# A change to a kernel

A Trainium2 kernel in raw Bass. Each change is traced through the code before it is run; then its result is given, and at the end why.

## The inputs

From the reference program:

~~~python
D_MODEL = 1024
BATCH = 1
SEQ = 2048
DEPTH = 1
EXPAND = 2
D_MIX = EXPAND * D_MODEL
D_CONV = D_MIX // 2
D_GMLP = D_MIX - D_CONV
CONV_GROUPS = 8
CONV_GROUP_DIM = D_CONV // CONV_GROUPS
GMLP_HEADS = 8
GMLP_HEAD_DIM = D_GMLP // GMLP_HEADS
CONV_WIDTH = 31
CONV_HALF = CONV_WIDTH // 2
CHUNK = 128
EPS = 1e-6
D_IN = 3 * D_CONV + 3 * D_GMLP
SPLITS = (D_CONV, 2 * D_CONV, 3 * D_CONV, 3 * D_CONV + D_GMLP, 3 * D_CONV + 2 * D_GMLP)
_first_inputs = first_inputs
_narrow_inputs = first_inputs
D_MIX_2 = D_MODEL
HYENA_WIDTH = D_MIX_2 // 2
POOL_WIDTH = D_MIX_2 - HYENA_WIDTH
HYENA_ORDER = 2
N_DIRECTIONS = 2
SHORT_CONV = 3
FILTER_EMB = 33
FILTER_BANDS = (FILTER_EMB - 1) // 2
FILTER_HIDDEN = 64
FAST_DECAY_PCT = 0.3
SLOW_DECAY_PCT = 1.5
DECAY_TARGET = 1e-2
POOL_WINDOWS = (2, 4, 8, 16)
POOL_GROUP = POOL_WIDTH // len(POOL_WINDOWS)
HYENA_IN = (HYENA_ORDER + 1) * HYENA_WIDTH
PROJ_WIDTH = HYENA_IN + HYENA_WIDTH + 2 * POOL_WIDTH
GRID_W = 64
ATT_HEADS = 8
def setup_inputs(seed=0):
    out = dict(first_inputs(seed))
    for name, value in second_inputs(seed + 1).items():
        if name != "x":
            out[name + "_2"] = value
    for name, value in third_inputs(seed + 2).items():
        if name != "x":
            out[name + "_3"] = value
    return out
def setup_inputs(seed=0):
    import zlib
    import numpy as np
    out = dict(_drawn_inputs(seed))
    spreads = {}
    factors = {'b_out_3': 8.0}
    for name, (base, spread) in spreads.items():
        noise = np.random.default_rng([zlib.crc32(name.encode()), seed]).standard_normal(out[name].shape)
        drawn = base * np.exp(spread * noise) if base else spread * noise
        out[name] = __import__('jax').numpy.asarray(drawn.astype(out[name].dtype))
    for name, factor in factors.items():
        out[name] = (out[name] * factor).astype(out[name].dtype)
    return out
~~~

## The kernel

This version passes the check below. Parts that the changes do not touch are left out, as marked.

~~~python
import math
from contextlib import ExitStack
import numpy as np
import concourse.bass as bass
from concourse import mybir
F32 = mybir.dt.float32
F32R = mybir.dt.float32r
ACT = mybir.ActivationFunctionType
ALU = mybir.AluOpType
AXX = mybir.AxisListType.X
S_LEN = 2048
D = 1024
EPS = 1e-6
TWO_PI = 2 * math.pi
# ... lines 15 to 17 left out
class Sig:
    def __init__(self, c, sem, step, n):
        self.c, self.sem, self.step, self.n, self.at = c, sem, step, n, {}
    def up(self, ev):
        self.n[0] += self.step
        if self.c.counting:
            assert ev not in self.at, ev
            self.at[ev] = self.n[0]
        assert self.at[ev] == self.n[0], ev
        return self.sem, self.step
# ... lines 28 to 31 left out
    def end(self):
        return self.sem, max(self.at.values(), default=0)
class Count:
    def wait_ge(self, sem, value):
        return self
    def then_inc(self, sem, value):
        return self
# ... lines 39 to 47 left out
        self.bank, self.before = {}, {}
# ... lines 49 to 53 left out
        self.before[key] = self.held.get(b)
# ... lines 55 to 59 left out
def make_context(nc, ctx, A):
# ... lines 61 to 63 left out
    def sig(name, on=None, step=1):
# ... lines 65 to 70 left out
    def dsig(name, on=None):
        return sig(name, on, 16)
    c.sig, c.dsig = sig, dsig
    c.NF = 52688
    c.pair = ctx.enter_context(nc.sbuf_tensor("pair", [128, 2, 128], mybir.dt.int32))
# ... lines 76 to 85 left out
    def view(name, off, *dims, r=False):
        n = 1
        for d in dims:
            n *= d
        assert off + n <= c.NF, (name, off, dims)
        v = nc.alloc_sbuf_tensor_at(name, [128, n], F32R if r else F32, offset=base + 4 * off, align_bytes=4)[:, :]
        if len(dims) == 2:
            return v.rearrange("p (a b) -> p a b", b=dims[1])
        if len(dims) == 3:
            return v.rearrange("p (a b c) -> p a b c", b=dims[1], c=dims[2])
        return v
    c.view = view
# ... lines 98 to 103 left out
    c.R0 = 1330
# ... lines 105 to 110 left out
    c.Y = nc.dram_tensor("y_tiles", (16, 128, S_LEN), F32, kind="Internal").ap()
    c.GD = nc.dram_tensor("g_tiles", (24, 128, S_LEN), F32, kind="Internal").ap()
    c.const_ld, c.const_ms = dsig("const_ld"), sig("const_ms")
    c.by_act, c.by_dve = sig("bank_read_by_act"), sig("bank_read_by_dve")
# ... lines 115 to 120 left out
    c.row_ld = [dsig(f"row_ld{i}") for i in range(8)]
# ... lines 122 to 124 left out
def take_bank(e, c, key, banks=None):
    banks = banks or c.banks
    p = banks.take(key)
    before = banks.before[key]
    if before is not None:
        e.wait_ge(*emptied(c, before))
    return p
# ... lines 132 to 136 left out
        self.c, self.blk, self.ring, self.tiles = c, blk, ring, tiles
        self.raw = c.view(f"wraw_{blk}", off, 2, 1024)
# ... lines 139 to 150 left out
        dram, col = self.tiles[n]
# ... lines 152 to 175 left out
        tb, j = i // 4, (i % 4) * 128
# ... lines 177 to 184 left out
def out_half(e, c, p, KT, yh, yl, WO, h, before=None):
    for k in range(KT):
        if before is not None:
            before(k)
        wh, wl = WO[:, k, h * 512:(h + 1) * 512], WO[:, k, 1024 + h * 512:1024 + (h + 1) * 512]
        e.matmul(p[:, :], yh(k), wh, start=k == 0, stop=False)
        e.matmul(p[:, :], yh(k), wl, start=False, stop=False)
        t = e.matmul(p[:, :], yl(k), wh, start=False, stop=k == KT - 1)
    return t
# ... lines 194 to 260 left out
    L = S_LEN
# ... lines 262 to 268 left out
    tb = np.stack([2048 - n - 32 * i for n in range(32)])
# ... lines 270 to 286 left out
def window_constants():
# ... lines 288 to 296 left out
    same = s // 16 == t // 16
    pair = np.stack([same & (s <= t), same & (s >= t)]).astype(np.int32)
# ... lines 299 to 317 left out
    def col(name):
        t, a, n = cols[name]
        return c.pcol[:, t, a:a + n]
# ... lines 321 to 323 left out
    c.cols, c.col, c.convw = cols, col, convw
def b1_layout(c):
    L = c.b1 = K()
    R0, R2, view, take = c.R0, c.R2, c.view, c.take
    param_cols(c)
    L.ss, L.rstd = view("b1_ss", take(16), 16), view("b1_rstd", take(16), 16)
    L.ms, L.cs = view("b1_ms", take(16), 16), view("b1_cs", take(8), 8)
    L.rows = [view(f"b1_x{i}", R0 + 3 * 8192 + i * 1024, 1024) for i in range(8)] + \
             [view(f"b1_x{8 + i}", R2 + 10240 + i * 1024, 1024) for i in range(8)]
    L.wa = view("w_ada", R0, 6, 8, 512)
# ... lines 334 to 336 left out
    L.W = Stream(c, 1, R2, 4, tiles, lambda n: 2 if n > 40 and n % 2 else 1)
    L.srow = view("ada_row", R2 + 2048, 2048)
    L.grow, L.brow = view("gate_row_sb", R2 + 4096, 1024), view("gate_bias", R2 + 5120, 1024)
    L.tmp = view("ht_tmp", R2 + 6144, 4, 512)
    L.junk = view("b1_junk", R2 + 6144, 1024)
    L.praw = view("par_raw", R2 + 8192, 4, 128)
    o = R2 + 10240
    L.AP = [view("conv_in0", o, 2080), view("conv_in1", o + 2080, 2080)]
    L.CV = view("conv_acc", o + 4160, 2048)
    L.sgt = view("b1_sig", o + 6208, 2, 512)
    L.ost = view("b1_ost", o + 7232, 2, 512)
    L.bst = view("v_stats", take(384), 16, 24)
    L.mv, L.rs = view("v_mv", take(32), 16, 2), view("v_rs", take(16), 16)
    L.s2 = view("x1_ss", take(32), 2, 16)
    L.WO = view("wo1", R0, 16, 2048, r=True)
    L.woraw = view("wo1_raw", R2 + 12288, 4, 1024)
    L.LD = view("o1_ld", R2, 4, 1024)
    L.fg, L.gate = view("final_g", R2 + 4096, 1024), view("gate_b", R2 + 5120, 1024)
    L.BT, L.wsT = view("sg_bias", R2 + 6144, 8, 128), view("w_s_t", R2 + 7168, 8, 128)
    p = [R2 + 8192, R2 + 12288]
    L.yh = [view(f"o1_yh{q}", p[q], 2, 1024, r=True) for q in range(2)]
    L.yl = [view(f"o1_yl{q}", p[q] + 2048, 2, 1024, r=True) for q in range(2)]
    L.sq = [view(f"o1_sq{q}", p[q] + 1024, 1024) for q in range(2)]
    L.red = [view(f"o1_red{q}", p[q] + 3072, 256) for q in range(2)]
    L.mu = [view(f"o1_mu{q}", p[q] + 3328, 128) for q in range(2)]
    L.rsd = [view(f"o1_rsd{q}", p[q] + 3456, 128) for q in range(2)]
    L.X, L.T = view("o1_x", R2 + 16384, 1024), view("o1_t", R2 + 17408, 1024)
    L.GR = c.nc.dram_tensor("gate_row", (1024,), F32, kind="Internal").ap()
    L.VR = c.nc.dram_tensor("v_rows", (S_LEN, D), F32, kind="Internal").ap()
    L.slots, n = [], 0
    for ch in range(8):
        L.slots += [("w", n), ("w", n + 1)]
        for tb in range(4):
# ... lines 370 to 374 left out
        for tb in range(4):
# ... lines 376 to 381 left out
    L.conv, jobs = {}, []
    for at, s in enumerate(L.slots):
        many = {"glu": 4, "a": 4, "gate": 4, "bg": 2, "u": 2, "v": 6, "conv": 62}.get(s[0], 0)
        L.conv[at], jobs = jobs[:many], jobs[many:]
        if s[0] == "conv":
            jobs = [(s[1], h, j) for h in range(2) for j in range(31)]
    L.conv_rest = jobs
    L.ostr, L.sgr, L.sg_user = {}, {}, {}
# ... lines 390 to 397 left out
    L.ost_at = {n: s for s, n in L.ostr.items()}
    sig, dsig = c.sig, c.dsig
    L.par_zero, L.par_ld, L.par_tr = sig("par_zero"), dsig("par_ld"), sig("par_turned")
    L.x_ld = [dsig(f"x_ld{q}") for q in range(4)]
    L.ost_out = [dsig(f"b1_out{q}", L.x_ld[q]) for q in range(2)]
    L.wa_ld = [dsig(f"w_ada_ld{q}") for q in range(2)]
    L.brow_ld = dsig("gate_bias_ld")
    L.stat, L.scaled = sig("b1_row_stats"), sig("b1_rows_scaled")
    L.ada, L.ms_done = sig("ada_done"), sig("ada_shift_scale")
    L.gate_st = dsig("gate_row_st")
    L.pads = sig("conv_pads")
    L.conv_step = sig("conv_step")
    L.cv_out = [dsig(f"conv_out{h}") for h in range(2)]
    L.bn = sig("v_stats_done")
    L.wo_ld = [dsig(f"wo_ld{r}") for r in range(4)]
    L.wo_hi, L.wo_lo_dve, L.wo_lo_pool = sig("wo_hi"), sig("wo_lo_dve"), sig("wo_lo_pool")
    c.wo_ld, c.wo_hi, c.wo_lo_dve, c.wo_lo_pool = L.wo_ld, L.wo_hi, L.wo_lo_dve, L.wo_lo_pool
    L.mv_done, L.o_ld, L.c_ld = sig("v_mean_var"), [dsig(f"o1_ld{q}") for q in range(4)], dsig("o1_const_ld")
    L.o_act, L.o_dve, L.o_pool, L.o_pe = sig("o1_act"), sig("o1_dve"), sig("o1_pool"), sig("o1_pe")
    L.xin, L.x1_st = dsig("o1_x_ld"), dsig("x1_st")
def b1_sp(e, c):
    L, A = c.b1, c.A
# ... lines 420 to 453 left out
    L = c.b1
# ... lines 455 to 458 left out
    L = c.b1
# ... lines 460 to 481 left out
    L = c.b1
# ... lines 483 to 485 left out
    L, A, col = c.b1, c.A, c.col
# ... lines 487 to 504 left out
        e.activation(L.junk, L.rows[i], ACT.Square, accum_out=L.ss[:, i:i + 1]).then_inc(*L.stat.up(("sq", i)))
# ... lines 506 to 510 left out
    for tb in range(4):
# ... lines 512 to 532 left out
        elif s[0] in ("glu", "bg"):
# ... lines 534 to 541 left out
        elif s[0] in ("gate", "v"):
# ... lines 543 to 568 left out
def b1_ost_free(e, c, r):
    L = c.b1
    if r >= 2:
        e.wait_ge(*L.ost_out[r % 2][1, r - 2])
        before = L.ost_at[r - 2]
# ... lines 574 to 576 left out
    L = c.b1
# ... lines 578 to 580 left out
    L, A = c.b1, c.A
# ... lines 582 to 629 left out
        e.activation(L.T, L.X, ACT.Square, accum_out=s).then_inc(*L.o_act.up(("xsq", i)))
# ... lines 631 to 634 left out
        e.activation(L.T, L.X, ACT.Square, accum_out=L.s2[:, 1, i:i + 1]).then_inc(*L.o_act.up(("x1sq", i)))
# ... lines 636 to 638 left out
    L, col = c.b1, c.col
# ... lines 640 to 655 left out
    for tb in range(4):
# ... lines 657 to 718 left out
    L = c.b1
# ... lines 720 to 722 left out
    L = c.b1
# ... lines 724 to 760 left out
        e.scalar_tensor_tensor(rsd, p[:, 128:256], 1.0 / D, rsd, ALU.mult, ALU.subtract).then_inc(*c.by_dve.up(("st", i)))
# ... lines 762 to 799 left out
    L = c.b1
    for tb in range(4):
# ... lines 802 to 835 left out
def b1_pe(e, c):
    L = c.b1
# ... lines 838 to 856 left out
    for tb in range(4):
# ... lines 858 to 910 left out
    for i in range(16):
        q = i % 2
        def before(k):
            if k == 0:
                e.wait_ge(*L.o_dve["l0", i])
            if k == 8:
                e.wait_ge(*L.o_pool["l1", i])
            if i == 0:
                e.wait_ge(*(L.wo_lo_pool if k % 2 else L.wo_lo_dve)[1, k])
# ... lines 920 to 933 left out
    for tb in range(4):
# ... lines 935 to 941 left out
def b2_layout(c):
    L = c.b2 = K()
    R0, R2, view, sig, dsig = c.R0, c.R2, c.view, c.sig, c.dsig
# ... lines 945 to 947 left out
    L.W = Stream(c, 2, R2, 3, [(w_in, q * 128) for q in cols], lambda n: 1)
    o = R2 + 8192
    L.rows = view("b2_rows", o, 8, 1024)
    L.B = [view(f"b2_b{i}", o + 2064 * i, 2064) for i in range(4)]
    L.ost = view("b2_ost", o + 8256, 4, 512)
# ... lines 953 to 981 left out
    B = c.b1
# ... lines 983 to 1093 left out
def b2_dve(e, c):
# ... lines 1095 to 1109 left out
    for s in L.slots:
        if s[0] == "pool":
# ... lines 1112 to 1122 left out
            cur, nxt, lo, hi, d = L.B[2], L.B[3], 1, 2063, 1
            for m in range(g):
# ... lines 1125 to 1127 left out
                cur, nxt, lo, hi, d = nxt, cur, lo + d, hi - d, 2 * d
# ... lines 1129 to 1210 left out
def hy_layout(c):
# ... lines 1212 to 1233 left out
    B = c.b1
# ... lines 1235 to 1416 left out
def hy_dve(e, c):
# ... lines 1418 to 1422 left out
    hi = float(np.float32(6.28125))
    mid = float(np.float32(TWO_PI - 6.28125))
    lo = float(np.float32(TWO_PI - 6.28125 - float(np.float32(TWO_PI - 6.28125))))
# ... lines 1426 to 1696 left out
def o2_pool(e, c):
# ... lines 1698 to 1720 left out
    for i in range(16):
# ... lines 1722 to 1725 left out
        X = L.X[:, i % 2, :]
# ... lines 1727 to 1729 left out
def o2_pe(e, c):
# ... lines 1731 to 1747 left out
    for i in range(16):
        q = i % 2
        def before(k):
            if k == 0:
                e.wait_ge(*L.yl_done[i])
            if i == 0:
                e.wait_ge(*(c.wo_lo_pool if k % 2 else c.wo_lo_dve)[2, k])
        for h in range(2):
            p = take_bank(e, c, ("out", 2, i, h))
            out_half(e, c, p, 8, lambda k: L.yh[q][:, k * 128:(k + 1) * 128], lambda k: L.yl[q][:, k * 128:(k + 1) * 128],
                     L.WO, h, before if h == 0 else None).then_inc(*L.o_pe.up((i, h)))
# ... lines 1759 to 1765 left out
def b3_layout(c):
    L = c.b3 = K()
    view, sig, dsig, R0 = c.view, c.sig, c.dsig, c.R0
# ... lines 1769 to 1776 left out
    L.WO, L.WOraw = view("wo3", R0, 8, 2048, r=True), view("wo3_raw", R0, 8, 2048)
    o = al(2048)
    L.rows, L.QC, L.KC = view("x2_rows_sb", o, 2, 1024), view("chain_q", o, 2, 512), view("chain_kv", o + 1024, 2, 512)
    o = at[0]
    L.OST, L.RQ = view("b3_ost", al(1536), 3, 512), view("rec_q", al(512), 512)
# ... lines 1782 to 1788 stand in the diff
    L.QD, L.KD, L.KE, L.QE = (view(f"rec_{n}", al(m * 256), m, 256) for n, m in (("qd", 2), ("kd", 2), ("ke", 2), ("qe", 4)))
    L.K32 = [view(f"rec_k32_{d}", al(512), 2, 256) for d in range(2)]
# ... lines 1791 to 1793 left out
    L.lb, L.SB = view("o3_shift", o + 1024, 1024), view("chain_s", o + 2048, 8, 128)
# ... lines 1795 to 1808 left out
    def dram(name, *shape):
        return c.nc.dram_tensor(name, shape, F32, kind="Internal").ap()
# ... lines 1811 to 1818 left out
    H, B1, B2 = c.hy, c.b1, c.b2
# ... lines 1820 to 1824 left out
    L.pool0 = sig("b3_zeros", B1.pads)
# ... lines 1826 to 1829 left out
    L.qe_st, L.kv_st, L.o_st = [dsig(f"chain_q_st{i}") for i in range(4)], [dsig(f"chain_kv_st{i}") for i in range(2)], [dsig(f"rec_o_st{i}") for i in range(2)]
    L.vis_ld, L.v_ld = [dsig(f"att_ld{i}", H.b_ld[i]) for i in range(2)], [dsig(f"att_v_ld{i}", H.k_ld[i]) for i in range(2)]
    L.sg_ld, L.y_st = [dsig(f"att_gate_ld{i}", H.b_ld[2 + i]) for i in range(2)], [dsig(f"att_y_st{i}", H.dec_ld[i]) for i in range(2)]
    L.a_pe, L.a_act, L.a_dve, L.b_pe, L.b_dve = sig("att_pe"), sig("att_act"), sig("att_dve"), sig("bias_flipped"), sig("bias_masked")
    L.ch_ld, L.fo_ld = [dsig(f"chain_ld{i}", H.a_ld[i]) for i in range(2)], [dsig(f"fin_ld{i}", s) for i, s in enumerate(H.a_ld[2:4] + H.u_ld[0:2])]
# ... lines 1835 to 1841 stand in the diff
    L.tiles, slots, pre, post = [], [], {}, {}
    def before(s, *step):
        pre.setdefault(s, []).append(step)
    def after(s, *step):
        post.setdefault(s, []).append(step)
    def col(kind, i, column):
        L.tiles.append((kind, i, column))
        slots.append([("col", len(L.tiles) - 1, tb, kind, i)])
    def pair(kind, q, column):
        n = len(L.tiles)
        assert n % 2 == 0
# ... lines 1853 to 1886 stand in the diff
        n = units[0][1]
        last[n] = s
# ... lines 1889 to 1891 left out
    for n in range(144):
        u = slots[last[n]][0]
        L.last_unit[n] = u
        if n >= 4:
            after(last[n - 4], "ld", n)
            before(last[n - 4] + 2, "split", n)
    L.begin = [36 * tb for tb in range(4)]
# ... lines 1899 to 1908 stand in the diff
        if d:
            after(e + 2, "qst", n)
            after(e + 4, "kvst", n)
# ... lines 1912 to 1921 stand in the diff
        L.first_step.setdefault(v, m)
        L.last_step[v] = m
    L.avs = [(v, a) for v, (pr, groups, g0, g1) in enumerate(L.visits) for a in groups]
    def att_at(m, s):
        v, a, j = L.steps[m]
        after(s, "qk", m)
        before(s + 1, "div", m)
        after(s + 1, "turn", m)
        after(s + 2, "val", m)
        if j == 0:
            before(s, "sg", L.avs.index((v, a)))
        if j == 3:
            if where.get(m + 1) == s:
                after(s + 2, "att_o", L.avs.index((v, a)))
            else:
                before(s + 3, "att_o", L.avs.index((v, a)))
    for pr in range(4):
        after(5 + 6 * pr, "bias_ld", pr)
# ... lines 1940 to 1989 stand in the diff
            L.order += [("turn_x", 4 * (s // 36) + j) for j in range(4)]
        if s < 144:
            L.order += slots[s]
            if s + 6 in L.begin:
                L.order += [("row_ld", 4 * ((s + 6) // 36) + j) for j in range(2)]
# ... lines 1995 to 2001 stand in the diff
            L.ostr[u] = len(L.ostr)
    L.put_of = {}
# ... lines 2004 to 2030 left out
def b3_sp(e, c):
# ... lines 2032 to 2035 left out
    def ld(n):
# ... lines 2037 to 2041 left out
    def row_ld(i):
# ... lines 2043 to 2060 left out
    def visit(v):
        pr, groups, g0, g1 = L.visits[v]
# ... lines 2063 to 2122 left out
    for s in L.order:
# ... lines 2124 to 2161 left out
        elif k == "ost":
# ... lines 2163 to 2165 left out
            e.dma_start(L.OD[hd][:, 512 * tb:512 * tb + 512], L.O[:, b % 2, :]).then_inc(*L.o_st[b % 2].up(b))
        elif k == "wo":
            if s[1] == 0:
                e.wait_ge(*L.done[L.last_unit[143]])
            if s[1] >= 4:
                e.wait_ge(*L.wo_hi[s[1] - 4])
            e.dma_start(L.WOraw[:, s[1], 1024:2048], A["w_out_3"][0][s[1] * 128:(s[1] + 1) * 128, :]).then_inc(*L.wo_ld[s[1] % 4].up(("wo", s[1])))
        elif k == "ch_ld":
# ... lines 2174 to 2176 left out
            if n < 2:
                for q in range(4):
                    e.wait_ge(*L.qe_st[q].end())
                for q in range(2):
                    e.wait_ge(*L.kv_st[q].end())
                    e.wait_ge(*L.o_st[q].end())
            else:
                e.wait_ge(*L.ch_pe[n - 2])
                e.wait_ge(*L.ch_dve[n - 2, 0])
            e.dma_start(L.QC[:, n % 2, :], L.QED[hd][:, sl]).then_inc(*L.ch_ld[n % 2].up((n, "q")))
            e.dma_start(L.KC[:, n % 2, :], L.KVD[hd][:, sl]).then_inc(*L.ch_ld[n % 2].up((n, "kv")))
        elif k == "fin_ld":
            n = s[1]
            tb, hd = chain_unit(n)
            sl = slice(512 * tb, 512 * tb + 512)
            if n >= 4:
                e.wait_ge(*L.ry_st[n % 4][n - 4])
            else:
                e.wait_ge(*L.r_pe[63, "out", 1])
            e.dma_start(L.FO[n % 4], L.OD[hd][:, sl]).then_inc(*L.fo_ld[n % 4].up((n, "o")))
            stored((tb, "rg", hd))
            e.dma_start(L.GF[:, n % 4, :], c.GD[16 + hd][:, sl]).then_inc(*L.fo_ld[n % 4].up((n, "gate")))
        elif k == "fin2":
            for n in (s[1] - 1, s[1]):
                tb, hd = chain_unit(n)
                e.wait_ge(*L.fin_d[n, 1])
                e.dma_start(c.Y[4 + hd][:, 512 * tb:512 * tb + 512], L.FO[n % 4]).then_inc(*L.ry_st[n % 4].up(n))
        elif k == "o_const":
            e.wait_ge(*L.r_pe[63, "out", 1])
            for q in range(3):
                e.wait_ge(*L.ost_st[q].end())
# ... lines 2208 to 2234 stand in the diff
    L, b_in = c.b3, c.col("b_in_3")
    for s in b2_done(c):
        e.wait_ge(*s)
    def split(n):
        e.wait_ge(*L.w_ld[n % 4][n])
        e.activation(L.W[:, n % 4, 0:1024], L.Wraw[:, n % 4, 1024:2048], ACT.Copy).then_inc(*L.hi.up(n))
# ... lines 2241 to 2247 left out
    def unit(u):
        n, tb, kind, i = u[1:5]
        if kind == "f":
# ... lines 2251 to 2254 left out
            e.activation(L.FG[:, d, :], L.pb[u][:, :], ACT.Sigmoid, bias=b_in[:, 20 + 4 * d + hd:21 + 4 * d + hd]).then_inc(*c.by_act.up(u))
        elif kind in ("rg", "ag"):
# ... lines 2257 to 2260 left out
            e.activation(L.OST[:, r % 3, :], L.pb[u][:, :], ACT.Silu, bias=b_in[:, b:b + 1]).then_inc(*c.by_act.up(u))
# ... lines 2262 to 2285 left out
    for s in L.order:
# ... lines 2287 to 2305 left out
        elif k == "prod":
# ... lines 2307 to 2310 left out
            e.activation(L.AT[:, n % 2, :], L.ra["prod", n][:, 0:256], ACT.Copy).then_inc(*L.r_act.up((n, "at")))
        elif k == "state":
            n = s[1]
            if L.units[n][2]:
# ... lines 2315 to 2317 left out
                e.activation(L.KVS[:, n % 2, :], L.rb["kv", n][:, 256:512], ACT.Copy).then_inc(*c.by_act.up(("kv", n)))
        elif k == "out":
            n = s[1]
            tb, hd, d, h = L.units[n]
            if d and h:
                b = 4 * tb + hd
                e.wait_ge(*L.r_pe[n, "out", 1])
                if b >= 2:
                    e.wait_ge(*L.o_st[b % 2][b - 2])
                e.activation(L.O[:, b % 2, :], L.ob["o", b][:, :], ACT.Copy).then_inc(*c.by_act.up(("o", b)))
        elif k == "qk":
            m = s[1]
            x, st = L.E[:, m % 4, 0:128 * len(step_bias(L, m)[1])], L.st[:, m % 4, :]
            e.wait_ge(*L.a_dve["max", m])
            e.activation(x, x, ACT.Exp, bias=st[:, 0:1], accum_out=st[:, 1:2]).then_inc(*L.a_act.up(("exp", m)))
        elif k == "turn":
            m = s[1]
            w = 128 * len(step_bias(L, m)[1])
            e.wait_ge(*L.a_pe["turn", m])
# ... lines 2337 to 2347 stand in the diff
            if n >= 2:
                e.wait_ge(*L.fin_d[n - 2, 1])
# ... lines 2350 to 2352 left out
        elif k == "fin2":
            for n in (s[1] - 1, s[1]):
                e.wait_ge(*L.fin_p[n])
                e.activation(L.NF[:, n % 2, :], L.fb["fin", n][:, :], ACT.Ln, scale=1.0 / 128, bias=c.eps).then_inc(*c.by_act.up(("fin", n)))
            for n in (s[1] - 1, s[1]):
                e.wait_ge(*c.by_act["fin", n])
# ... lines 2359 to 2366 stand in the diff
            e.wait_ge(*L.o_dve["mv", i])
            e.activation(v, L.sto[:, i % 2, 13:14], ACT.Ln, bias=L.eps5).then_inc(*L.o_act.up((i, 0)))
            e.wait_ge(*L.o_act[i, 0])
            e.activation(v, v, ACT.Exp, scale=-0.5).then_inc(*L.o_act.up((i, 1)))
def before_hd(tb, hd):
    return (tb, hd - 1) if hd else (tb - 1, 3)
def b3_dve(e, c):
# ... lines 2374 to 2378 left out
    for d, nm in enumerate(("lb_fwd_logits_3", "lb_bwd_logits_3")):
        l, a = c.col(nm), 32 * d
        m, e0, e1, lo = (L.lbv[:, a + 4 * i:a + 4 * i + 4] for i in range(4))
        e.tensor_tensor(m, l[:, 0:4], l[:, 4:8], ALU.max).then_inc(*L.bound_d.up((d, "max")))
        e.wait_ge(*L.bound_d[d, "max"])
        e.tensor_tensor(e0, l[:, 0:4], m, ALU.subtract).then_inc(*L.bound_d.up((d, "sub0")))
        e.tensor_tensor(e1, l[:, 4:8], m, ALU.subtract).then_inc(*L.bound_d.up((d, "sub")))
# ... lines 2386 to 2390 left out
        e.tensor_tensor(lo, e0, m, ALU.mult).then_inc(*L.bound_d.up((d, "lo")))
        e.wait_ge(*L.bound_d[d, "lo"])
        e.tensor_scalar(L.lbv[:, a + 16:a + 20], lo, -1.0, 1.0, ALU.mult, ALU.add).then_inc(*L.bound_d.up((d, "span")))
# ... lines 2394 to 2440 left out
    def element(n):
# ... lines 2442 to 2459 left out
        end = v3(bb, 128)[:, :, 127:128].to_broadcast([128, 2, 128])
# ... lines 2461 to 2469 left out
    def state(n):
# ... lines 2471 to 2485 left out
    def bias(pr):
# ... lines 2487 to 2496 left out
    for s in L.order:
# ... lines 2498 to 2534 left out
        elif k == "qk":
# ... lines 2536 to 2538 left out
            x, st = L.E[:, m % 4, 0:128 * len(gs)], L.st[:, m % 4, :]
            e.wait_ge(*L.a_pe["qk", m])
            if m >= 4:
                e.wait_ge(*L.a_pe["turn", m - 4])
            else:
                e.wait_ge(*L.rd_st[0])
            e.scalar_tensor_tensor(x, L.ab["qk", m][:, 0:128 * len(gs)], 64 ** -0.5, L.BT[:, v % 2, bs], ALU.mult, ALU.add).then_inc(*c.by_dve.up(("qk", m)))
            e.wait_ge(*c.by_dve["qk", m])
            e.tensor_reduce(st[:, 0:1], x, AXX, ALU.max, negate=True).then_inc(*L.a_dve.up(("max", m)))
        elif k == "div":
            m = s[1]
            x, st = L.E[:, m % 4, 0:128 * len(step_bias(L, m)[1])], L.st[:, m % 4, :]
            e.wait_ge(*L.a_act["exp", m])
            e.reciprocal(st[:, 2:3], st[:, 1:2]).then_inc(*L.a_dve.up(("rec", m)))
            e.wait_ge(*L.a_dve["rec", m])
            e.tensor_scalar(x, x, st[:, 2:3], None, ALU.mult).then_inc(*L.a_dve.up(("div", m)))
        elif k == "att_o":
            w = s[1]
            v, a = L.avs[w]
            m = L.first_step[v] + 4 * (a - L.visits[v][1][0]) + 3
            e.wait_ge(*L.a_pe["val", m])
            e.wait_ge(*L.sg_ld[w % 2][w])
            if w >= 2:
                e.wait_ge(*L.y_st[w % 2][w - 2])
# ... lines 2563 to 2573 stand in the diff
            chain_state(e, c, n, tb, hd)
        elif k == "ch_o":
            n = s[1]
            e.wait_ge(*L.ch_pe[n])
            e.wait_ge(*L.fo_ld[n % 4][n, "gate"])
            e.tensor_tensor(L.FO[n % 4], L.FO[n % 4], L.cb["chain", n][:, :], ALU.add).then_inc(*c.by_dve.up(("chain", n)))
        elif k == "fin2":
            for n in (s[1] - 1, s[1]):
                hd, yo = n % 4, L.FO[n % 4]
                e.wait_ge(*L.fin_a[n, "rs"])
# ... lines 2584 to 2609 stand in the diff
    return first_of(at // 4, hd) + at % 4 // 2
def chain_state(e, c, n, tb, hd):
    L = c.b3
    e.wait_ge(*L.ch_ld[n % 2][n, "kv"])
    if n == 0:
        e.wait_ge(*L.r_pe[63, "out", 1])
        for q in L.qe_st:
            e.wait_ge(*q.end())
    for m in range(4):
        j, k = 3 - m, 4 * (n // 4) + m
        to, now, kv = chain_slot(L, hd, k + 1), chain_slot(L, hd, k), L.KC[:, n % 2, (3 - m) * 128:(4 - m) * 128]
        if k == 0:
            e.tensor_copy(to, kv).then_inc(*L.ch_dve.up((n, 1)))
        else:
            e.wait_ge(*state_in(L, n, m))
            e.scalar_tensor_tensor(to, now, L.decb[:, 4 * tb + hd, j:j + 1], kv, ALU.mult, ALU.add).then_inc(*L.ch_dve.up((n, (m + 1) % 4)))
# ... lines 2626 to 2630 left out
def b3_pool(e, c):
# ... lines 2632 to 2638 left out
    def split(n):
        e.wait_ge(*L.hi[n])
        e.tensor_tensor(L.W[:, n % 4, 1024:2048], L.Wraw[:, n % 4, 1024:2048], L.W[:, n % 4, 0:1024], ALU.subtract).then_inc(*L.lo.up(n))
    for n in range(4):
        split(n)
    for s in L.order:
# ... lines 2645 to 2647 left out
        elif k == "el":
            n = s[1]
            k = inputs_of(L, n)[1]
            for lv, (B, x, kd, qs, ks) in enumerate(levels(L, n)):
                e.wait_ge(*L.r_act[n, "k", lv])
                e.tensor_tensor(kd[:, :, ks], kd[:, :, ks], v3(k, B)[:, :, ks], ALU.mult).then_inc(*L.r_pool.up((n, lv)))
            for name, t in (("kd", L.KD), ("ke", L.KE)):
# ... lines 2655 to 2677 stand in the diff
        e.wait_ge(*s)
    def turn_x(i):
        for g in range(2):
            p = take_bank(e, c, ("x", i, g), L.pb)
            e.wait_ge(*L.row_ld[i % 2][i])
# ... lines 2683 to 2685 left out
    def unit(u):
# ... lines 2687 to 2690 left out
        if u[0] == "col":
            e.wait_ge(*L.lo[n])
# ... lines 2693 to 2697 left out
        else:
            e.wait_ge(*L.lo[n + 1])
# ... lines 2700 to 2737 left out
    def state(n):
# ... lines 2739 to 2767 left out
    def values(m):
        v, a, j = L.steps[m]
        pr, groups, g0, g1 = L.visits[v]
# ... lines 2771 to 2783 left out
    for s in L.order:
# ... lines 2785 to 2802 left out
        elif k == "qk":
            m = s[1]
            v, a, j = L.steps[m]
            pr, groups, g0, g1 = L.visits[v]
# ... lines 2807 to 2810 left out
            e.matmul(p[:, 0:128 * len(gs)], L.QB[v % 2][:, 4 * (a - groups[0]) + j, :],
                     L.AK[:, v % 2, 4 * (gs[0] - g0):4 * (gs[-1] - g0 + 1), COL0[j]:COL0[j] + 32], start=True, stop=True).then_inc(*L.a_pe.up(("qk", m)))
        elif k == "turn":
# ... lines 2814 to 2818 left out
            t.then_inc(*L.a_pe.up(("turn", m)))
        elif k == "val":
            values(s[1])
        elif k == "chain":
# ... lines 2823 to 2825 left out
            if n == 0:
                e.wait_ge(*c.by_dve["prod", 63])
            e.wait_ge(*L.ch_ld[n % 2][n, "kv"])
# ... lines 2829 to 2835 left out
            t.then_inc(*L.ch_pe.up(n))
        elif k == "fin":
            n = s[1]
            p = take_bank(e, c, ("fin", n), L.fb)
# ... lines 2840 to 2844 left out
        elif k == "o":
            i, h = s[1:]
            def before(k):
# ... lines 2848 to 2856 stand in the diff
def sp_program(e, c):
    b1_sp(e, c)
# ... lines 2859 to 2946 left out
~~~

## The check

Each version is built for the chip and then run in the instruction-level simulator with its race detector on. The run must end, and the outputs must be finite and agree with the reference within bounds. A version can fail by a data race, a semaphore race, a deadlock, NaN or inf, wrong values, a read of memory that it has not written, or a refusal by the build. The simulator fills memory that was never written with NaN and refuses most reads of bytes that still belong to an earlier tile.

## Change 1, to the kernel above

~~~diff
--- before.py
+++ after.py
@@ -1782,7 +1782,8 @@
     L.KK, L.BB, L.WB = view("rec_k", al(1024), 2, 512), view("rec_b", al(1024), 2, 512), view("rec_w", al(512), 512)
     L.FG, L.VH = view("rec_f", al(1024), 2, 512), view("rec_v", al(2048), 4, 512)
     L.reset, L.vb = view("scan_reset", al(512), 512), view("value_bias", al(1024), 2, 512)
-    L.Y2, L.Y2raw = view("o3_y", o, 2, 2048, r=True), view("o3_y_raw", o, 2, 2048)
+    at_y = [o, o + 2048, R0 + 16384]
+    L.Y2, L.Y2raw = [view(f"o3_y{i}", a, 2048, r=True) for i, a in enumerate(at_y)], [view(f"o3_y_raw{i}", a, 2048) for i, a in enumerate(at_y)]
     L.XO, L.bo, L.lg = view("o3_x", o + 4096, 3, 1024), view("o3_bias", o + 7168, 1024), view("o3_gain", o + 8192, 1024)
     o = at[0]
     L.X = [view(f"rec_x{i}", al(512), 2, 256) for i in range(3)]
@@ -1835,7 +1836,7 @@
     L.ry_st = [dsig(f"rec_y_st{i}", s) for i, s in enumerate(H.k_ld[2:4] + [H.g_ld, c.ost_out[3]])]
     L.ch_pe, L.ch_dve, L.fin_a, L.fin_p, L.fin_d = sig("chain_pe"), sig("chain_dve"), sig("fin_act"), sig("fin_pe"), sig("fin_dve")
     L.wo_ld, L.wo_hi, L.wo_lo = [dsig(f"wo3_ld{i}", L.w_ld[i]) for i in range(4)], sig("wo3_hi"), sig("wo3_lo")
-    L.c3_ld, L.y_ld, L.x_ld = dsig("o3_const_ld", B1.wa_ld[1]), [dsig(f"o3_y_ld{i}") for i in range(2)], [dsig(f"o3_x_ld{i}") for i in range(3)]
+    L.c3_ld, L.y_ld, L.x_ld = dsig("o3_const_ld", B1.wa_ld[1]), [dsig(f"o3_y_ld{i}") for i in range(2)] + [dsig("o3_y_ld2", L.row_ld[0])], [dsig(f"o3_x_ld{i}") for i in range(3)]
     L.out_st = [dsig(f"out_st{i}") for i in range(3)]
     L.o_pe, L.o_dve, L.o_act, L.o_pool = sig("o3_pe", B2.o_pe), sig("o3_dve", B2.o_dve), sig("o3_act", B2.o_act), sig("o3_pool", B2.o_pool)
 def b3_order(L):
@@ -1853,34 +1854,47 @@
         L.tiles.extend([(kind, q, column), (kind, q, column + 1)])
         slots.extend([[("row", n, tb, kind, q, 2 * t)] for t in range(2)])
     rq = {}
+    def forget(hd):
+        col("f", (hd, 0), 20 + hd)
+        col("f", (hd, 1), 24 + hd)
+        rq[tb, hd] = len(slots)
+        col("rq", hd, 16 + hd)
+    aq = []
     for tb in range(4):
-        for q in range(2):
-            pair("i", q, 28 + 2 * q)
-        for hd in range(4):
-            col("f", (hd, 0), 20 + hd)
-            col("f", (hd, 1), 24 + hd)
-            rq[tb, hd] = len(slots)
-            col("rq", hd, 16 + hd)
-            if tb < 3:
-                for kind, column in (("rg", 32), ("ag", 12), ("aq", 0), ("ak", 4)):
+        if tb < 3:
+            for hd in range(4):
+                if hd == 0 and tb == 0:
+                    for q in range(2):
+                        pair("i", q, 28 + 2 * q)
+                forget(hd)
+                col("rg", hd, 32 + hd)
+                if hd == 0 and tb:
+                    for q in range(2):
+                        pair("i", q, 28 + 2 * q)
+                for kind, column in (("ag", 12), ("aq", 0), ("ak", 4)):
                     col(kind, hd, column + hd)
-            elif hd < 2:
-                if hd == 0:
-                    col("rg", hd, 32 + hd)
-                pair("v", hd, 8 + 2 * hd)
-                if hd == 1:
-                    col("rg", hd, 32 + hd)
-                col("ak", hd, 4 + hd)
-            else:
-                col("rg", hd, 32 + hd)
-                for kind, i, column in ((("ak", 2, 6), ("ak", 3, 7), ("aq", 0, 0)) if hd == 2 else (("aq", 1, 1), ("aq", 2, 2), ("aq", 3, 3))):
-                    col(kind, i, column)
-        if tb < 3:
             for q in range(2):
                 pair("v", q, 8 + 2 * q)
         else:
             for i in range(4):
-                col("ag", i, 12 + i)
+                col("ak", i, 4 + i)
+            for q in range(2):
+                pair("v", q, 8 + 2 * q)
+            for q in range(2):
+                pair("i", q, 28 + 2 * q)
+            for d in range(2):
+                col("f", (0, d), 20 + 4 * d)
+            for hd in range(4):
+                rq[tb, hd] = len(slots)
+                col("rq", hd, 16 + hd)
+                aq.append(len(slots))
+                col("aq", hd, hd)
+                col("ag", hd, 12 + hd)
+                if hd < 3:
+                    col("f", (hd + 1, 0), 21 + hd)
+                col("rg", hd, 32 + hd)
+                if hd < 3:
+                    col("f", (hd + 1, 1), 25 + hd)
     assert len(slots) == 144 and len(L.tiles) == 144
     last = {}
     for s, units in enumerate(slots):
@@ -1899,10 +1913,10 @@
     L.units = [(tb, hd, d, h) for tb in range(4) for hd in range(4) for d in range(2) for h in range(2)]
     for n, (tb, hd, d, h) in enumerate(L.units):
         r = rq[tb, hd]
-        e = r + (1, 2, 4, 5)[2 * d + h]
+        e = r + ((1, 2, 3, 4) if tb == 3 else (1, 2, 4, 5))[2 * d + h]
         if d == 0 and h == 0:
             before(r, "log", tb, hd)
-        before(e, "el", n)
+        (after if tb == 3 else before)(e, "el", n)
         after(e + 2, "prod", n)
         after(e + 3, "state", n)
         after(e + 4, "out", n)
@@ -1912,10 +1926,10 @@
         if d and h:
             after(e + 5, "ost", n)
     L.visits = []
-    for groups in ([0], [1, 2], [3, 4], [7], [5, 6]):
-        for pr in range(4):
-            g0, g1 = max(groups[0] - 1, 0), min(groups[-1] + 1, 7)
-            L.visits.append((pr, groups, g0, g1))
+    sets = [(pr, groups) for groups in ([0], [1, 2], [3, 4]) for pr in range(4)] + [(pr, groups) for pr in range(4) for groups in ([7], [5, 6])]
+    for pr, groups in sets:
+        g0, g1 = max(groups[0] - 1, 0), min(groups[-1] + 1, 7)
+        L.visits.append((pr, groups, g0, g1))
     L.steps = [(v, a, j) for v, (pr, groups, g0, g1) in enumerate(L.visits) for a in groups for j in range(4)]
     L.first_step, L.last_step = {}, {}
     for m, (v, a, j) in enumerate(L.steps):
@@ -1940,50 +1954,49 @@
         after(9 + 6 * pr, "bias", pr)
         after(11 + 6 * pr, "bias_st", pr)
     where = {}
-    for m, (v, a, j) in enumerate(L.steps):
-        g = v // 4
-        k = m - (0, 16, 48, 80, 96)[g]
-        if g == 0:
-            s = 36 + 3 + 2 * k
-        elif g < 3:
-            s = 36 * (g + 1) + 3 + k
+    for m in range(len(L.steps)):
+        if m < 16:
+            where[m] = 36 + 3 + 2 * m
+        elif m < 48:
+            where[m] = 72 + 3 + m - 16
+        elif m < 80:
+            where[m] = 108 + 3 + (m - 48) // 2
         else:
-            s = 147 + k // 2 if g == 3 else 155 + 2 * k // 3
-        where[m] = s
-    for v in range(len(L.visits)):
-        s = where[L.first_step[v]] - 5
-        if v % 4 == 0:
-            s += 3 if v // 4 < 4 else 0
-        after(max(s, where[L.last_step[v - 2]] + 2 if v >= 2 else 0), "visit", v)
+            where[m] = 128 + (m - 80) // 2
+    for v, (pr, groups, g0, g1) in enumerate(L.visits):
+        ready = (36, 72, 108)[v // 4] if v < 12 else aq[pr] + 1
+        after(max(ready + 1, where[L.first_step[v]] - 6, where[L.last_step[v - 2]] + 2 if v >= 2 else 0), "visit", v)
     for m in range(len(L.steps)):
         att_at(m, where[m])
-    t0 = 144
     for k in range(8):
-        after(t0 + k // 4, "wo", k)
-    for q, tb in enumerate(range(3, -1, -1)):
-        for hd in range(4):
-            n, s = 4 * q + hd, t0 + 1 + 4 * q + hd
-            after(s - 2 if n >= 2 else s, "ch_ld", n)
-            after(s - 2 if n in (2, 3) else s if n < 2 else t0 + 4 * q - 4 + (hd | 1) + 5, "fin_ld", n)
-            after(s + 1, "chain", n)
-            after(s + 2, "ch_o", n)
-            after(s + 3, "fin", n)
-            if n % 2:
-                after(s + 4, "fin2", n)
-    o0 = t0 + 19
-    L.seq = [15, 14] + list(range(9, -1, -1)) + [13, 12, 11, 10]
-    after(o0 - 2, "o_const")
+        after(144 if k < 4 else 148, "wo", k)
+    for k in range(0, 8, 4):
+        before(148 if k < 4 else 152, "wo_split", k)
+    c0 = 150
+    for n in range(16):
+        s = c0 + n
+        after(s - 1 if n >= 2 else c0, "ch_ld", n)
+        after(s + 4 - 3 + n % 2 if n >= 4 else c0, "fin_ld", n)
+        after(s + 1, "chain", n)
+        after(s + 2, "ch_o", n)
+        after(s + 3, "fin", n)
+        if n % 2:
+            after(s + 4, "fin2", n)
+    o0 = c0 + 10
+    after(o0 - 3, "o_const")
     for i in range(16):
         s = o0 + 2 * i
         after(s - 4, "y_ld", i)
-        before(s - 2, "y_split", i)
+        before(s - 1, "y_split", i)
+        after(s - 3, "x_ld", i)
         after(s, "o", i, 0)
         after(s + 1, "o", i, 1)
         after(s + 2, "o_end", i)
+        after(s + 3, "o_st", i)
     end = max(max(pre), max(post)) + 1
     L.order = []
     rank = {"split": 0, "log": 1, "div": 2, "el": 3, "sg": 4, "y_split": 5, "att_o": 1.5,
-            "ld": 0, "val": 1, "turn": 2, "qk": 3, "bias": 4, "out": 5, "state": 6, "prod": 7, "chain": 8, "ch_o": 9, "o": 10, "o_end": 11}
+            "ld": 0, "val": 1, "turn": 2, "qk": 3, "bias": 4, "out": 0.3, "state": 0.4, "prod": 0.5, "ch_o": 8, "chain": 9, "o": 10, "o_end": 11, "fin_ld": 22, "y_ld": 23, "o_st": 24, "x_ld": 25, "ch_ld": 26}
     for s in range(end):
         L.order += sorted(pre.get(s, []), key=lambda x: rank.get(x[0], 20))
         if s in L.begin:
@@ -1995,7 +2008,7 @@
             L.order += [("put", u) for u in (slots[s - 1] if s else [])]
         if s == 144:
             L.order += [("put", u) for u in slots[143]]
-        L.order += sorted(post.get(s, []), key=lambda x: rank.get(x[0], 20))
+        L.order += sorted(post.get(s, []), key=lambda x: 30 if x[0] == "el" else rank.get(x[0], 20))
     L.ostr = {}
     for u in L.order:
         if u[0] in ("col", "row") and u[3] in ("aq", "ak", "ag", "rg", "v"):
@@ -2208,27 +2221,36 @@
             for n, dst in (("b_out_3", L.bo), ("ln_gain_3", L.lg), ("ln_bias_3", L.lb)):
                 e.dma_start(dst, row(A, n).partition_broadcast(128)).then_inc(*L.c3_ld.up(n))
         elif k == "y_ld":
-            i = s[1]
-            if i >= 2:
-                e.wait_ge(*L.o_pe[i - 2, 1])
-            it = L.seq[i]
+            i, it = s[1], 15 - s[1]
+            b = y_buffer(i)
+            if i == 6:
+                e.wait_ge(*L.ch_pe[15])
+                e.wait_ge(*L.ch_dve[15, 0])
+            elif i >= 2:
+                e.wait_ge(*L.o_pe[i - 2 if i < 6 else i - 3, 1])
             if it < 4:
                 for q in L.ry_st:
                     e.wait_ge(*q.end())
+            else:
+                for n in range(12 - 4 * (it // 4), 16 - 4 * (it // 4)):
+                    e.wait_ge(*L.ry_st[n % 4][n])
             for w in att_needed(L, it):
                 e.wait_ge(*L.y_st[w % 2][w])
-            e.dma_start(L.Y2raw[:, i % 2, 1024:2048].rearrange("p (k t) -> p k t", k=8), c.Y[0:8, :, it * 128:(it + 1) * 128].rearrange("k p t -> p k t")) \
-                .then_inc(*L.y_ld[i % 2].up(i))
+            e.dma_start(L.Y2raw[b][:, 1024:2048].rearrange("p (k t) -> p k t", k=8), c.Y[0:8, :, it * 128:(it + 1) * 128].rearrange("k p t -> p k t")) \
+                .then_inc(*L.y_ld[b].up(i))
+        elif k == "x_ld":
+            i, it = s[1], 15 - s[1]
             if i >= 3:
                 e.wait_ge(*L.out_st[i % 3][i - 3])
             e.dma_start(L.XO[:, i % 3, :], c.X2[it * 128:(it + 1) * 128, :]).then_inc(*L.x_ld[i % 3].up(i))
-        elif k == "o_end":
-            i = s[1]
-            e.wait_ge(*L.o_pool["y", i])
-            it = L.seq[i]
+        elif k == "o_st":
+            i, it = s[1], 15 - s[1]
+            e.wait_ge(*L.o_dve["n", i])
             e.dma_start(c.out[it * 128:(it + 1) * 128, :], L.XO[:, i % 3, :]).then_inc(*L.out_st[i % 3].up(i))
     for s in L.out_st:
         e.wait_ge(*s.end())
+def y_buffer(i):
+    return i % 2 if i < 6 else (i - 4) % 3
 def att_needed(L, i):
     return [w for w, (v, a) in enumerate(L.avs) if a == i // 2]
 def b3_act(e, c):
@@ -2337,11 +2359,10 @@
             if m >= 3:
                 e.wait_ge(*L.a_pe["val", m - 3])
             e.activation(L.PT[:, m % 3, 0:w], L.ab["turn", m][:, 0:w], ACT.Copy).then_inc(*c.by_act.up(("turn", m)))
-        elif k == "wo":
-            if s[1] % 4 == 3:
-                for q in range(s[1] - 3, s[1] + 1):
-                    e.wait_ge(*L.wo_ld[q % 4]["wo", q])
-                    e.activation(L.WO[:, q, 0:1024], L.WOraw[:, q, 1024:2048], ACT.Copy).then_inc(*L.wo_hi.up(q))
+        elif k == "wo_split":
+            for q in range(s[1], s[1] + 4):
+                e.wait_ge(*L.wo_ld[q % 4]["wo", q])
+                e.activation(L.WO[:, q, 0:1024], L.WOraw[:, q, 1024:2048], ACT.Copy).then_inc(*L.wo_hi.up(q))
         elif k == "fin":
             n = s[1]
             e.wait_ge(*c.by_dve["chain", n])
@@ -2359,8 +2380,9 @@
                 e.activation(L.NF[:, n % 2, :], L.NF[:, n % 2, :], ACT.Exp, scale=-0.5).then_inc(*L.fin_a.up((n, "rs")))
         elif k == "y_split":
             i = s[1]
-            e.wait_ge(*L.y_ld[i % 2][i])
-            e.activation(L.Y2[:, i % 2, 0:1024], L.Y2raw[:, i % 2, 1024:2048], ACT.Copy).then_inc(*L.o_act.up(("hi", i)))
+            b = y_buffer(i)
+            e.wait_ge(*L.y_ld[b][i])
+            e.activation(L.Y2[b][:, 0:1024], L.Y2raw[b][:, 1024:2048], ACT.Copy).then_inc(*L.o_act.up(("hi", i)))
         elif k == "o_end":
             i = s[1]
             v = L.sto[:, i % 2, 14:15]
@@ -2563,11 +2585,6 @@
             to = "p (r j q) -> p r j q"
             e.tensor_tensor(L.YS[:, w % 2, :].rearrange(to, r=4, j=4), c.P[4][:, 256 * (w % 2):256 * (w % 2) + 256].rearrange("p (j r q) -> p r j q", j=4, r=4),
                             L.SG[:, w % 2, :].rearrange(to, r=4, j=4), ALU.mult).then_inc(*c.by_dve.up(("att_o", w)))
-        elif k == "wo":
-            if s[1] % 4 == 3:
-                for q in range(s[1] - 3, s[1] + 1, 2):
-                    e.wait_ge(*L.wo_hi[q])
-                    e.tensor_tensor(L.WO[:, q, 1024:2048], L.WOraw[:, q, 1024:2048], L.WO[:, q, 0:1024], ALU.subtract).then_inc(*c.wo_lo_dve.up((3, q)))
         elif k == "chain":
             n = s[1]
             tb, hd = 3 - n // 4, n % 4
@@ -2584,26 +2601,34 @@
                 e.scalar_tensor_tensor(yo, yo, gain[:, hd:hd + 1], L.NF[:, n % 2, :], ALU.mult, ALU.mult).then_inc(*L.fin_d.up((n, 0)))
                 e.wait_ge(*L.fin_d[n, 0])
                 e.tensor_tensor(yo, yo, L.GF[:, n % 4, :], ALU.mult).then_inc(*L.fin_d.up((n, 1)))
+        elif k == "o_const":
+            e.wait_ge(*L.c3_ld["ln_bias_3"])
+            e.tensor_scalar(L.bo, L.bo, 2.0 ** -0.25, None, ALU.mult).then_inc(*L.o_dve.up("bias"))
         elif k == "y_split":
             i = s[1]
             e.wait_ge(*L.o_act["hi", i])
-            e.tensor_tensor(L.Y2[:, i % 2, 1024:2048], L.Y2raw[:, i % 2, 1024:2048], L.Y2[:, i % 2, 0:1024], ALU.subtract).then_inc(*L.o_dve.up(("lo", i)))
+            y, raw = L.Y2[y_buffer(i)], L.Y2raw[y_buffer(i)]
+            e.tensor_tensor(y[:, 1024:2048], raw[:, 1024:2048], y[:, 0:1024], ALU.subtract).then_inc(*L.o_dve.up(("lo", i)))
         elif k == "o":
             i, h = s[1:]
             X, sl = L.XO[:, i % 3, :], slice(512 * h, 512 * h + 512)
             e.wait_ge(*L.o_pe[i, h])
-            e.wait_ge(*L.x_ld[i % 3][i])
+            e.wait_ge(*L.o_pool["bias", i])
             e.scalar_tensor_tensor(X[:, sl], X[:, sl], 2.0 ** 0.25, L.pb["out", 3, i, h][:, :], ALU.mult, ALU.add).then_inc(*c.by_dve.up(("out", 3, i, h)))
         elif k == "o_end":
             i = s[1]
             X, st = L.XO[:, i % 3, :], L.sto[:, i % 2, :]
-            e.wait_ge(*L.o_pool["bias", i])
+            e.wait_ge(*c.by_dve["out", 3, i, 1])
             for h in range(2):
                 e.bn_stats(st[:, 6 * h:6 * h + 6], X[:, h * 512:(h + 1) * 512]).then_inc(*L.o_dve.up(("st", i, h)))
             e.wait_ge(*L.o_dve["st", i, 1])
             e.bn_aggr(st[:, 12:14], st[:, 0:12]).then_inc(*L.o_dve.up(("mv", i)))
+            e.wait_ge(*L.o_dve["mv", i])
+            e.wait_ge(*L.c3_ld["ln_bias_3"])
+            e.scalar_tensor_tensor(X, X, st[:, 12:13], L.lg, ALU.subtract, ALU.mult).then_inc(*L.o_dve.up(("c", i)))
+            e.wait_ge(*L.o_dve["c", i])
             e.wait_ge(*L.o_act[i, 1])
-            e.tensor_scalar(X, X, st[:, 12:13], st[:, 14:15], ALU.subtract, ALU.mult).then_inc(*L.o_dve.up(("n", i)))
+            e.scalar_tensor_tensor(X, X, st[:, 14:15], L.lb, ALU.mult, ALU.add).then_inc(*L.o_dve.up(("n", i)))
 def rq_unit(L, tb, hd):
     return next(u for u in L.order if u[0] == "col" and u[2:5] == (tb, "rq", hd))
 def chunk_unit(hd, at):
@@ -2655,23 +2680,16 @@
                 v = t[:, n % 2, :]
                 e.wait_ge(*L.r_act[n, "qd" if name == "kd" else "ke"])
                 e.tensor_tensor(v, v, k, ALU.mult).then_inc(*L.r_pool.up((n, name)))
-        elif k == "wo":
-            if s[1] % 4 == 3:
-                for q in range(s[1] - 2, s[1] + 1, 2):
-                    e.wait_ge(*L.wo_hi[q])
-                    e.tensor_tensor(L.WO[:, q, 1024:2048], L.WOraw[:, q, 1024:2048], L.WO[:, q, 0:1024], ALU.subtract).then_inc(*c.wo_lo_pool.up((3, q)))
-        elif k == "o" and s[2] == 1:
+        elif k == "wo_split":
+            for q in range(s[1], s[1] + 4):
+                e.wait_ge(*L.wo_hi[q])
+                e.tensor_tensor(L.WO[:, q, 1024:2048], L.WOraw[:, q, 1024:2048], L.WO[:, q, 0:1024], ALU.subtract).then_inc(*c.wo_lo_pool.up((3, q)))
+        elif k == "x_ld":
             i = s[1]
-            e.wait_ge(*c.by_dve["out", 3, i, 1])
-            e.wait_ge(*L.c3_ld["ln_bias_3"])
+            e.wait_ge(*L.x_ld[i % 3][i])
+            if i == 0:
+                e.wait_ge(*L.o_dve["bias"])
             e.tensor_tensor(L.XO[:, i % 3, :], L.XO[:, i % 3, :], L.bo, ALU.add).then_inc(*L.o_pool.up(("bias", i)))
-        elif k == "o_end":
-            i = s[1]
-            X = L.XO[:, i % 3, :]
-            e.wait_ge(*L.o_dve["n", i])
-            e.tensor_tensor(X, X, L.lg, ALU.mult).then_inc(*L.o_pool.up(("g", i)))
-            e.wait_ge(*L.o_pool["g", i])
-            e.tensor_tensor(X, X, L.lb, ALU.add).then_inc(*L.o_pool.up(("y", i)))
 def b3_pe(e, c):
     L = c.b3
     for s in b2_done(c):
@@ -2848,9 +2866,9 @@
                 if k == 0:
                     e.wait_ge(*L.o_dve["lo", i])
                 if i == 0:
-                    e.wait_ge(*(c.wo_lo_pool if k % 2 else c.wo_lo_dve)[3, k])
-            p = take_bank(e, c, ("out", 3, i, h), L.pb)
-            out_half(e, c, p, 8, lambda k: L.Y2[:, i % 2, k * 128:(k + 1) * 128], lambda k: L.Y2[:, i % 2, 1024 + k * 128:1024 + (k + 1) * 128],
+                    e.wait_ge(*c.wo_lo_pool[3, k])
+            p, y = take_bank(e, c, ("out", 3, i, h), L.pb), L.Y2[y_buffer(i)]
+            out_half(e, c, p, 8, lambda k: y[:, k * 128:(k + 1) * 128], lambda k: y[:, 1024 + k * 128:1024 + (k + 1) * 128],
                      L.WO, h, before if h == 0 else None).then_inc(*L.o_pe.up((i, h)))
 def value_unit(L, tb, hd, t):
     return next(u for u in L.order if u[0] == "row" and u[2:] == (tb, "i", hd // 2, t))
~~~

### Trace

1. Hunks in diff order.
- Layout: `L.Y2`/`L.Y2raw` become lists of three 2048-float buffers at `o`, `o + 2048` and `R0 + 16384`.
- Semaphores: a third `y_ld`, built on `L.row_ld[0]`.
- Tile order: a new slot order, with tb 3 rearranged (ak, v, i, f, then rq/aq/ag/f/rg/f per head).
- Recurrence: tb 3 uses steps r+1..r+4 and runs `el` after the slot.
- Visits: [7] and [5,6] alternate per pr.
- Schedule: new `where`, `visit`, `wo`, `wo_split`, chain, `fin`, `y_ld`, `x_ld`, `o_st` slots and new ranks.
- SP: `y_ld` gains per-unit `ry_st` waits; `x_ld` and `o_st` are split off.
- ACT: `wo_split`, and `y_split` through `y_buffer`.
- DVE: loses its half of the weight split, scales `L.bo`, and finishes the norm alone.
- Pool: takes all eight weight splits and adds the bias at `x_ld`.
- PE: waits `c.wo_lo_pool[3, k]` for every k and reads `L.Y2[y_buffer(i)]`.

2. Slot count. tb 0 to 2 use 4 heads × 7 tiles + 4 (i) + 4 (v) = 36 each. tb 3 uses ak 108-111, v 112-115, i 116-119, f 120-121. Then heads 0 to 2 take six each from 122, and head 3 takes four (140-143). The total is 144. Pairs begin at even n (0, 2, 32, 34, 40, 42, 68, 70, 76, 78, 104, 106, 112, 114, 116, 118), so `assert n % 2 == 0` holds. `aq` is [123, 129, 135, 141].

3. Does the late i pair in tb 1 miss its reader? With rq at 38, e is 39 and `state` comes after slot 42. Head 0 uses q = 0, whose two row slots are 40 and 41, ahead of the post list of slot 42. The order serves it.

4. Does tb 3's denser recurrence invert anything? For head 0, `el` sits at the end of posts 123, 124, 125, 126. The prod of unit n-2 is in the same post list as `el` of n, at rank 0.5 against 30, so it comes first. The state of n-2 follows one slot later. Previously `el` also fell after prod and before state of n-2. The waits inside `element` are left out, so nothing is concluded from them.

5. Attention steps: 16 + 32 + 32 + 48 = 128. `where` gives 39..69, 75..106, 111..126 and 128..151. Visit 12 falls at max(125, 122, 124) = 125, and visits 13 to 19 fall at 128, 131, 135, 137, 141, 143, 147. Each comes after its aq slot and before its first step. The last `att_o` is before slot 154, ahead of the first `y_ld`. `att_needed` searches `L.avs` by group, so the new visit order is followed.

6. Y buffers. `y_buffer` gives 0,1,0,1,0,1 for i = 0..5, then 2,0,1,2,... Trip 5 waits `o_pe[3, 1]` (buffer 1). Trip 7 waits `o_pe[4, 1]` (buffer 0). Trip 15 uses buffer 2 and waits `o_pe[12, 1]`, its previous user. Trip 6 waits `ch_pe[15]` and `ch_dve[15, 0]`, the readers of `QC`/`KC`. That fits an overlay on `o = al(2048)`, but the base of that area is left out.

7. Output weights. `wo` 0-3 load after 144, `wo_split` 0 is before 148, `wo` 4-7 load after 148 and wait `wo_hi[0..3]`, and `wo_split` 4 is before 152. Each ACT wait is for a load earlier in SP's order. Pool increments `wo_lo_pool` (3, 0..7) in order, and PE waits those same names. No printed wait on `wo_lo_dve[3, ...]` remains.

8. SP's own order around the chain, with `c0 = 150`. For unit n, `s = c0 + n`, and odd n has `after(s + 4, "fin2", n)`. So `fin2` 1 is in slot 155, `fin2` 3 in 157, `fin2` 5 in 159 and `fin2` 15 in 169. On SP, `fin2` runs `for n in (s[1] - 1, s[1])` and issues the stores with `.then_inc(*L.ry_st[n % 4].up(n))`. The stores of units 2 and 3 are therefore issued by SP in slot 157.

9. Does `fin_ld` wait ahead of those stores? Its slot for n ≥ 4 is `s + 4 - 3 + n % 2`. n = 4 gives 155 and waits unit 0, stored in 155 at rank 20 before `fin_ld` at 22. n = 5 gives 157 and waits unit 1 (155). n = 6 gives 157 and waits unit 2, stored in 157 at rank 20. n = 7 gives 159 and waits unit 3 (157). These waits all look back.

10. Does `y_ld` look back as well? `o0 = c0 + 10` is 160, and `after(s - 4, "y_ld", i)` puts i = 0 in slot 156. There `it = 15 - 0 = 15`, so the `else` branch runs `for n in range(12 - 4 * (it // 4), 16 - 4 * (it // 4))`, which is n = 0, 1, 2, 3. It executes `e.wait_ge(*L.ry_st[n % 4][n])` for each. Units 0 and 1 were stored in 155. Units 2 and 3 are stored by `fin2` 3 in slot 157, which comes later in the same SP stream.

11. Could another increment meet that wait? `ry_st[2]` and `ry_st[3]` reuse `H.g_ld` and `c.ost_out[3]`. The value waited is the one recorded by `up(2)`, the old total plus 16. No earlier increment reaches it, and only SP's `fin2` raises it under that name. Could the order list move `fin2` 3 forward? Slots are appended by ascending s, and ranks sort only within one slot, so 156 precedes 157. The `wait_ge` sits on the issuing sequencer. The Trainium skill's DMA page says DMA engines do not wait on semaphores and that such a wait happens on the issuing sequencer before dispatch. SP therefore stops at unit 2 and never issues the store that would release it.

12. The `ry_st` waits of the other `y_ld` trips look back: i = 1 in 158 needs units 0-3 (157), i = 4 in 164 needs 4-7 (161), i = 8 in 172 needs 8-11 (165), and i = 12 in 180 needs all ends (169). Of the `ry_st` waits only the first trip's waits forward.

13. Remaining places. Pool's bias add waits `x_ld` and, for i = 0, `o_dve["bias"]`. DVE's `o` waits `o_pool["bias", i]`, `bn_stats` waits `by_dve["out", 3, i, 1]`, and the in-place steps wait "mv", "c" and `o_act[i, 1]`. `o_st` waits `o_dve["n", i]`, and `x_ld` waits `out_st` of i - 3, whose `o_st` is in slot o0 + 2i - 3; rank 24 against 25 puts the store first. The operands of the in-place steps are SBUF tensors with [P,1] scalars, legal for DVE, and Pool's bias add takes SBUF tensors.

14. Weighing: the self-wait in step 10 holds on every schedule, because both instructions are on SP in fixed order. Nothing found earlier fails. SP should stop in slot 156 waiting for its own slot-157 store, and the other engines then starve. The forecast is a deadlock.

Verdict before the run: it deadlocks (chance of passing: 4 in 100).

### Result

The version failed with a data race.

~~~text
RaceCondition: Single-core race (core 0)
READ(rec_o_rows) without proper synchronization with prior op WRITE(rec_o_rows) that updates rec_o_st1 to 128, but this READ only waited on rec_o_st1 >= 112. Both are SDMA packets (numbered per (queue, engine) ring, over the whole run, in the order their producers registered them): prior is packets on HWDGE queue of SP (qSPDynamicHW) engines 0,1,2,3,4,5,6,7,8,9,10,11,12,13,14,15 (#1307 on engine 0); current is packets on HWDGE queue of SP (qSPDynamicHW) engines 0,1,2,3,4,5,6,7,8,9,10,11,12,13,14,15 (#1316 on engine 0): same ring (engine 0), but no packet from #1307 up to (not including) #1316  [cut]
Prior Instruction I-27346 :  SP DMACopy wait:S[bank_read_by_act]>=740 out=[dt.float32@rec_o_rows_set+787968:[[2048, 128], [1, 512]]] in=[dt.float32@rec_o_213_set+512:[[1024, 128], [1, 512]]] queue=qSPDynamicHW mode=Copy oob_is_err=True cce_op=AluOpType.bypass single_packet=False ant_dge_precooked=True  update:S[rec_o_st1]+=16
Current Instruction I-27365 :  SP DMACopy wait:S[rec_pe]>=320 out=[dt.float32@fin_o_218_set+512:[[1024, 128], [1, 512]]] in=[dt.float32@rec_o_rows_set+787968:[[2048, 128], [1, 512]]] queue=qSPDynamicHW mode=Copy oob_is_err=True cce_op=AluOpType.bypass single_packet=False ant_dge_precooked=True  update:S[hy_u_ld1]+=16
~~~

## Trying a fix

The prior write is the `ost` store of b = 15, taking `rec_o_st1` to 128; the current read is `fin_ld` 3 of that block, covered only to 112. In slot 150 the new ranks put `fin_ld` (22) ahead of `ch_ld` (26), whose `o_st` end waits formerly came first. `r_pe[63, "out", 1]` does not order that store. The waits belong in `fin_ld` itself, since `ch_ld` must stay late.

The same SP schedule also has deadlocks. One is step 10's: `y_ld` 0 must follow `fin2` 3 in slot 157. In another, `fin_ld` 5 sits in 157 behind SP's `fin2` 3, which needs DVE's `fin2` 3, which follows `ch_o` 5, which needs `fin_ld` 5. The sign of `n % 2` is the slip: units 4 and 5 both become loadable in 155.

~~~diff
--- before.py
+++ after.py
@@ -1977,5 +1977,5 @@
         s = c0 + n
         after(s - 1 if n >= 2 else c0, "ch_ld", n)
-        after(s + 4 - 3 + n % 2 if n >= 4 else c0, "fin_ld", n)
+        after(s + 1 - n % 2 if n >= 4 else c0, "fin_ld", n)
         after(s + 1, "chain", n)
         after(s + 2, "ch_o", n)
@@ -1987,5 +1987,5 @@
     for i in range(16):
         s = o0 + 2 * i
-        after(s - 4, "y_ld", i)
+        after(max(s - 4, c0 + 7), "y_ld", i)
         before(s - 1, "y_split", i)
         after(s - 3, "x_ld", i)
@@ -2207,4 +2207,6 @@
             else:
                 e.wait_ge(*L.r_pe[63, "out", 1])
+                for q in L.qe_st + L.kv_st + L.o_st:
+                    e.wait_ge(*q.end())
             e.dma_start(L.FO[n % 4], L.OD[hd][:, sl]).then_inc(*L.fo_ld[n % 4].up((n, "o")))
             stored((tb, "rg", hd))
~~~

The last `ost` is in slot 149, so the end waits in 150 look back and cover every `rec_o_rows` store. Each pair of `fin_ld` now follows the `fin2` that frees its buffers, at rank 22 after 20, and precedes its `ch_o`. `y_ld` 0 follows `fin2` 3 at rank 23 after 20. No count or space changes. The remaining risk is an overlay whose base is left out, such as the third Y buffer or the output weights. Chance of passing: 72 in 100.

The patched version passed the check.

The pass confirms the patch as a whole: it cures the race and keeps the new schedule. No run tested a hunk alone or showed these deadlocks, and the patched version was not run on a chip. The `qe_st` and `kv_st` waits exceed what the race needs, though `ch_ld` 0 makes them in the same slot. "`ch_ld` must stay late" is unproven: no printed line requires it for `ch_ld` 0. `y_ld` 0 gives up one slot.

## Why change 1 failed

The deciding rule is the Trainium skill's DMA page: one queue or engine does not order a read after an earlier DMA's write, and the completion semaphore must be waited. Before the change `ch_ld` and `fin_ld` shared rank 20 and `ch_ld` 0 was inserted first, so its `end()` waits protected the loads behind it on SP. A chip could therefore read stale rows; not run.

The trace in hindsight. Step 9 opened `fin_ld` only for n ≥ 4 and only for waits that block. Its `else` branch was never asked who had written `L.OD`. Step 8 laid out SP's order around the chain without comparing the ranks of `fin_ld` and `ch_ld` in slot 150. Both were printed, as were the `o_st` waits inside `ch_ld`. Step 14's "Nothing found earlier fails" is thus false. Step 4 is too wide: for head 0 the prod of unit n-2 shares a post list with `el` of n only for the two units with d = 1. For the two with d = 0 it comes in an earlier slot, and so does the state. The old order before that state likewise held only for d = 1. The prod still comes before `el` in every case, and the race does not turn on it.

The deadlock of steps 10 and 11 recounts correctly, but the race in slot 150 stopped the run first, so that hang was not run. The patched version does not have it: `max(s - 4, c0 + 7)` puts `y_ld` 0 in 157, behind `fin2` 3.

Step 9 also checked SP's stream alone and missed the cycle across SP and DVE which the first try names. The patched version removes it by moving `fin_ld` 5 to slot 155. No run showed this cycle either. The slots counted in steps 8 to 10 stand.

To carry over. When a change reorders DMAs, check for each one that reads what an earlier DMA wrote that it is still ordered after that write's completion, by its own wait on the semaphore or by one that it comes after. Include waits that belonged to a neighbouring step which used to run first.
